# A change to a kernel

A Trainium2 kernel in raw Bass. Each change is traced through the code before it is run; then its result is given, and at the end why.

## The inputs

From the reference program:

~~~python
D_MODEL = 1024
BATCH = 1
SEQ = 512
DEPTH = 2
N_EVEN = (DEPTH + 1) // 2
N_ODD = DEPTH // 2
GDN_HEAD_DIM = 128
GDN_WIDTH = D_MODEL // 2
GDN_HEADS = GDN_WIDTH // GDN_HEAD_DIM
CONV_K = 4
CHUNK = 64
S5_WIDTH = D_MODEL - GDN_WIDTH
S5_GROUP = 16
S5_GROUPS = S5_WIDTH // S5_GROUP
S5_STATE = 64
SB_HEAD_DIM = 128
SB_HEADS = D_MODEL // SB_HEAD_DIM
QBLOCK = 128
FFN_HIDDEN = -(-8 * D_MODEL // (3 * 256)) * 256
EVEN_IN = 4 * GDN_WIDTH + 2 * GDN_HEADS + S5_WIDTH
NORM_EPS = 1e-6
kernel_name = "hybrid_gdn_s5_stickbreak_adaln"
~~~

The reference program's inputs, by name, type and shape:

~~~text
x: float32 [1, 512, 1024]
c: float32 [1, 1024]
ada_w: float32 [2, 1024, 6144]
ada_b: float32 [2, 6144]
norm_mix_w: float32 [2, 1024]
norm_ffn_w: float32 [2, 1024]
ffn_w_in: float32 [2, 1024, 5632]
ffn_w_out: float32 [2, 2816, 1024]
hy_w_in: float32 [1, 1024, 2568]
hy_conv_w: float32 [1, 4, 1536]
hy_a_log: float32 [1, 4]
hy_dt_bias: float32 [1, 4]
hy_head_norm_w: float32 [1, 128]
s5_lam_re: float32 [1, 32, 64]
s5_lam_im: float32 [1, 32, 64]
s5_log_dt: float32 [1, 32]
s5_b_re: float32 [1, 32, 64, 16]
s5_b_im: float32 [1, 32, 64, 16]
s5_c_re: float32 [1, 32, 16, 64]
s5_c_im: float32 [1, 32, 16, 64]
s5_d: float32 [1, 512]
s5_glu_w: float32 [1, 512, 512]
s5_glu_b: float32 [1, 512]
hy_w_out: float32 [1, 1024, 1024]
sb_w_in: float32 [1, 1024, 3072]
sb_w_out: float32 [1, 1024, 1024]
final_norm_w: float32 [1024]
~~~

## The kernel

This version passes the check below. Parts that the changes do not touch are left out, as marked.

~~~python
from contextlib import ExitStack
import numpy as np
import concourse.bass as bass
from concourse import mybir
F32 = mybir.dt.float32
F32R = mybir.dt.float32r
I32 = mybir.dt.int32
ALU = mybir.AluOpType
ACT = mybir.ActivationFunctionType
AX = mybir.AxisListType
P = 128
T = 512
D = 1024
KT = D // P
# ... lines 15 to 17 left out
NH = 4
# ... lines 19 to 26 left out
B_U, B_QKV, B_Z, B_GLU, B_OUT0, B_FF0 = 0, 4, 16, 20, 24, 32
FF_UNITS = 2 * (HALVES[0] + HALVES[1]) + 2 * 16
B_SB = B_FF0 + FF_UNITS
# ... lines 30 to 50 left out
def trunk(nc, x, c, ada_w, ada_b, norm_mix_w, norm_ffn_w, ffn_w_in, ffn_w_out, hy_w_in, hy_conv_w,
# ... lines 52 to 55 left out
    with ctx:
        base = -(-nc.sbuf_base // 64) * 64
        def at(name, offset, shape, dt=F32):
            return nc.alloc_sbuf_tensor_at(name, shape, dt, offset=base + round(offset * KB))
# ... lines 60 to 63 left out
        hn_hi = at("hn_hi", 64, [P, KT, T], F32R)
        hn_lo = at("hn_lo", 80, [P, KT, T], F32R)
        ff_hi = at("ff_hi", 96, [P, 12, T], F32R)
        ff_lo = at("ff_lo", 120, [P, 12, T], F32R)
        ada1_in = [at(f"ada1_in{s}", 144 + 12 * s, [P, 3072]) for s in range(2)]
        ada1_acc = at("ada1_acc", 168, [P, 3072])
# ... lines 70 to 86 left out
        m_pair, u_pair = (t[:, :, :].rearrange("p (i two) m -> p i two m", two=2) for t in (m_in, u_rows))
# ... lines 88 to 94 left out
        pw_re, pw_im = (at(n, 176.25 + 0.5625 * i, [P, SC + 1, PAIRS])
                        for i, n in enumerate(("pw_re", "pw_im")))
        f_co = at("f_co", 177.375, [P, 2, PAIRS])
        y_s5 = at("y_s5", 162, [P, 4, SC, NC])
# ... lines 99 to 104 stand in the diff
            return at(name, offset, [P, NH, TT, P])
        cq, ck, cv = (conv[:, w_, :, :].rearrange("p h (c i) -> p h c i", c=TT) for w_ in range(3))
# ... lines 107 to 122 left out
        out_tok = at("out_tok", 64, [P, TT, D])
# ... lines 124 to 128 left out
        ident, ones, triu, tril, below = (small(n, [P, P])
# ... lines 130 to 133 left out
        S = at("S", 194.5, [P, NH, P])
# ... lines 135 to 166 left out
        CONV, NMIX, NFFN, NFIN, GLUB, HNW = 0, 48, 64, 80, 88, 92
        banks = ctx.enter_context(nc.psum_tensor("banks", [P, 8, T], F32))
        bank = [banks[:, i, :] for i in range(8)]
# ... lines 170 to 172 left out
        def sem(name):
            return ctx.enter_context(nc.semaphore(name))
        raw_in = [sem(f"raw{s}_loaded") for s in range(2)]
        hi_done, lo_done = sem("weights_hi_done"), sem("weights_lo_done")
        block_done, block_free = sem("block_done"), sem("block_free")
# ... lines 178 to 183 left out
        xn_tok, xn_t, xn_done = sem("x_normed"), sem("x_normed_turned"), sem("x_normed_copied")
        ada0_ld = [sem(f"ada0_loaded{s}") for s in range(2)]
# ... lines 186 to 191 stand in the diff
        sq_done, sq_added, ss_done = sem("squares_ready"), sem("squares_added"), sem("mean_square_ready")
        sd_done, diag_done, rb_done = sem("norm_root_ready"), sem("norm_diag_ready"), sem("norm_rows_ready")
# ... lines 194 to 210 left out
        g_done, gc_sum, gc_diff, gates = (sem(n) for n in (
# ... lines 212 to 223 left out
        o_done, o_sq_done, o_root, on_done, mo_hi_done, mo_done = (sem(n) for n in (
# ... lines 225 to 262 left out
        def _(sp):
            def load_slot(n, s, views, first=False):
                if not first:
                    sp.wait_ge(lo_done, n - 1)
                for dst, src in views:
                    sp.dma_start(dst, src).then_inc(raw_in[s], 16)
            def cols(wt, col, k=KT, width=256):
                def views(s):
                    half = k // 2
                    dst = raw[s][:, 0:k * width].rearrange("p (k m) -> p k m", k=k)
                    src = wt[:, bass.ds(col, width)].rearrange("(k p) m -> p k m", p=P)
                    return [(dst[:, 0:half, :], src[:, 0:half, :]), (dst[:, half:k, :], src[:, half:k, :])]
                return views
            def ada0_tile(part, t):
                n = 8 * part + t
                if n >= 18:
                    sp.wait_ge(ada_used, n - 1)
                src = ada_w[0].rearrange("(p t) n -> p t n", t=8)[:, t, part * D:(part + 1) * D]
                sp.dma_start(ada0_in[n % 2][:, :], src).then_inc(ada0_ld[n % 2], 16)
            x_rows = x[0].rearrange("(t p) d -> p t d", p=P)
            for t in range(TT):
                sp.dma_start(x_tok[:, t, :], x_rows[:, t, :]).then_inc(x_in, 16)
            w = hy_w_in[0]
            U0 = 4 * W + 2 * NH
            for g in range(8):
                rows = ada_w[0].rearrange("(p t) n -> p t n", t=8)[:, 2 * (g % 4):2 * (g % 4) + 2, :]
                sp.dma_start(ada_first[g // 2][:, 2 * (g % 2):2 * (g % 2) + 2, :],
                             rows[:, :, (g // 4) * D:(g // 4 + 1) * D]).then_inc(first_ld[g], 16)
# ... lines 291 to 295 left out
            sp.wait_ge(hn_done, KT)
            sp.dma_start(skip[:, :, :].rearrange("p g h -> p (g h)"), s5_d.to_broadcast([GH, W]))\
              .then_inc(skip_in, 16)
            for t in range(4):
                sp.wait_ge(block_free, B_U + t + 1)
# ... lines 301 to 303 left out
            sp.wait_ge(u_out, 64)
# ... lines 305 to 307 left out
            for n in range(5, 8):
                load_slot(n, n % 2, cols(w, 256 * (n - 2))(n % 2))
            sp.wait_ge(v_done, 1)
            for t in range(8):
                ada0_tile(2, t)
                if t % 4 == 3:
                    load_slot(8 + t // 4, t // 4, cols(w, 256 * (6 + t // 4))(t // 4))
            for t in range(2):
                ada0_tile(3, t)
            for t in range(2, 7):
                ada0_tile(3, t)
            sp.wait_ge(k_done, 8)
            sp.wait_ge(skip_done, 1)
            for j in range(1, SC):
                sp.dma_start(m_in[j * GH:(j + 1) * GH, :, j * GH:P],
                             m_in[0:GH, :, 0:P - j * GH]).then_inc(m_done, 16)
            ada0_tile(3, 7)
            for s in range(2):
# ... lines 326 to 350 stand in the diff
                    def in_slots(i):
                        for s in range(2):
                            sp.wait_ge(lo_done, slot + 2 * i + s - 1)
                            dst = raw[s][:, :].rearrange("p (k two m) -> p k two m", k=KT, two=2)
                            for two in range(2):
                                src = ffn_w_in[layer][:, bass.ds(two * F + (first + s) * P + i * 256, P)]
                                sp.dma_start(dst[:, :, two, :], src.rearrange("(k p) m -> p k m", p=P))\
                                  .then_inc(raw_in[s], 16)
                    with sp.Fori(0, n_f // 2) as i:
                        in_slots(i)
                    slot += n_f
                    rows = ffn_w_out[layer][first * P:(first + n_f) * P, :]
                    with sp.Fori(0, 2) as i:
                        for s in range(4):
                            load_slot(slot + 4 * i + s, s % 2,
                                      cols(rows, 512 * i + 128 * s, k=n_f, width=P)(s % 2))
                    slot += 8
                    first += n_f
            ffn(0, 16)
            with sp.Fori(0, 2) as i:
                for pair in range(2):
                    for kind in range(3):
                        s = (3 * pair + kind) % 2
                        load_slot(54 + 6 * i + 3 * pair + kind, s,
                                  cols(sb_w_in[0], kind * D + 256 * pair + 512 * i)(s))
            early, late = sb_w_out[0][0:6 * P, :], sb_w_out[0][6 * P:8 * P, :]
            with sp.Fori(0, 2) as i:
                for s in range(2):
                    load_slot(66 + 2 * i + s, s, cols(early, 512 * i + 256 * s, k=6)(s))
            for s in range(2):
                load_slot(70 + s, s, cols(late, 512 * s, k=2, width=512)(s))
            ffn(1, 72)
            for t in range(TT):
                if t < 3:
                    sp.wait_ge(tok_dve, t + 1)
                else:
                    sp.wait_ge(tok_act, 1)
                sp.dma_start(out[0].rearrange("(t p) d -> p t d", p=P)[:, t, :],
                             out_tok[:, t, :]).then_inc(out_sem, 16)
            sp.wait_ge(out_sem, 16 * TT)
        @block.tensor
        def _(pe):
            def pass3(o, lh, ll, rh, rl, first, last):
# ... lines 394 to 400 stand in the diff
                for k in range(k_tiles):
                    if last_tile is not None and k == k_tiles - 1:
# ... lines 403 to 408 stand in the diff
            def four_blocks(slot, unit, rhs_hi, rhs_lo, k_tiles=KT, first=False):
                for s in range(2):
                    slot_ready(slot + s)
                    for j in range(2):
                        r = 2 * s + j
# ... lines 414 to 420 stand in the diff
                        pe.wait_ge(block_free, unit + two - 3)
                mh, ml = halves_of(whi[0]), halves_of(wlo[0])
                for k in range(KT):
                    pe.wait_ge(hn_done, 8 * n + k + 1)
                    for two in range(2):
                        last = pass3(bank[pair[two]][:, :], mh[:, k, two, :], ml[:, k, two, :], hn_hi[:, k, :],
# ... lines 427 to 439 stand in the diff
                for c_ in range(TT):
                    pe.matmul(bank[6][:, c_:c_ + 1], sq_sum[:, c_ * P:(c_ + 1) * P],
                              ones[:, 0:1], start=False, stop=False)
                pe.wait_ge(sq_done, 8 * n)
                for c_ in range(TT):
                    last = pe.matmul(bank[6][:, c_:c_ + 1], last_sq[:, c_ * P:(c_ + 1) * P],
                                     ones[:, 0:1], start=False, stop=c_ == TT - 1)
# ... lines 447 to 460 stand in the diff
                    for k in range(KT):
                        m = 8 * (part + n) + k
                        last = pe.matmul(bank[b][:, m:m + 1], acc[:, k * P:(k + 1) * P], ones[:, 0:1],
                                         start=True, stop=True)
                last.then_inc(mod_sum, 1)
# ... lines 466 to 470 left out
            def shift_tile(t):
                pe.wait_ge(first_ld[t // 2], 16)
                if t == 0:
                    pe.wait_ge(c_ready, 1)
                    pe.wait_ge(sq_zero, 1)
                    pe.matmul(bank[4][:, 0:KT], ones[:, :], sq_sum[:, 0:KT], start=True, stop=False)
# ... lines 477 to 506 left out
            pe.wait_ge(ada_used, 8)
# ... lines 508 to 538 left out
            def w_turned(first, n):
                pe.wait_ge(wt_done, 2)
                pe.wait_ge(ba_copied, 1)
                for q in range(first, first + n):
# ... lines 543 to 546 left out
                        pe.wait_ge(w_done, q - 2)
                    for r in range(4):
                        i = 4 * (q % 4) + r
# ... lines 550 to 562 stand in the diff
            pe.wait_ge(w_done, 8)
            pe.wait_ge(g_abs, 1)
            pe.wait_ge(u_in, 16 * SC)
            for part in range(2):
                for hb in range(2):
                    b = 4 + 2 * part + hb
                    for r in range(8):
                        for par in range(2):
                            i = 8 * hb + r
                            last = pe.matmul(bank[b][64 * par:64 * par + 64, r * NC:(r + 1) * NC],
                                             w_in[2 * part + hb][:, r, 64 * par:64 * par + 64],
                                             u_rows[:, 2 * i + par, :], start=True, stop=True)
                    last.then_inc(p_sum, 1)
            def squares_summed(w_, heads):
                for hd in heads:
                    pe.wait_ge(qk_sq, NH * w_ + hd + 1)
                    for c_ in range(TT):
                        last = pe.matmul(bank[6 - w_][:, TT * hd + c_:TT * hd + c_ + 1],
                                         tmp_o[hd % 2][:, c_ * P:(c_ + 1) * P], ones[:, 0:1],
                                         start=True, stop=True)
                    last.then_inc(qk_sum, 1)
            def taps():
# ... lines 585 to 589 left out
                pe.wait_ge(block_free, B_QKV + 6)
                for r in range(4):
                    for q, b in enumerate(TAP_BANKS):
                        pe.matmul(bank[b][0:48, r * P:(r + 1) * P], both_re[:, 4 * q + r, :],
                                  v_re[:, 4 * q + r, 0:SC, :], start=True, stop=False)
                    for q, b in enumerate(TAP_BANKS):
# ... lines 596 to 599 left out
            def gate_sums():
# ... lines 601 to 604 left out
                pe.matmul(bank[7][:, 356:372], ones[:, :], gl, start=True, stop=True).then_inc(gc_sum, 1)
            def after_third():
                squares_summed(1, (0, 1))
                gate_sums()
            blocks_then(4, B_QKV + 4, {2: lambda: squares_summed(0, (0, 1))})
# ... lines 610 to 620 stand in the diff
                    pe.wait_ge(drained[q % 4], q // 4)
                for c_ in range(n):
# ... lines 623 to 630 left out
            pe.wait_ge(mod_done, 2)
# ... lines 632 to 675 left out
                mul("d2t", hd, Da, DaT)
            for hd in range(NH):
# ... lines 678 to 683 stand in the diff
                mul("d4t", hd, Db, DbT)
            for hd in range(NH):
                wait_drained(pe, "d4t", hd)
                wait_drained(pe, "x1", hd)
                mul("x2", hd, DaT, X)
# ... lines 689 to 696 stand in the diff
                mul("x3", hd, DbT, X)
            pe.wait_ge(ys_done, 1)
            pe.wait_ge(mod_done, 3)
            four_blocks(10, B_GLU, ys_hi, ys_lo, k_tiles=4)
# ... lines 701 to 732 left out
            for c_ in range(TT):
                for hd in range(NH):
                    if c_ == 0:
# ... lines 736 to 740 left out
                        pe.wait_ge(block_free, B_OUT0)
# ... lines 742 to 747 left out
                for hd in range(NH):
# ... lines 749 to 752 left out
                    if c_ == TT - 1:
                        last.then_inc(o_done, 1)
# ... lines 755 to 770 left out
            for r in range(4):
                if r == 2:
# ... lines 773 to 777 left out
                    slot_ready(13)
# ... lines 779 to 783 left out
            for r in range(4, 8):
                if r % 2 == 0:
                    slot_ready(12 + r // 2)
                mixed(r, s5_half + gdn_half).then_inc(block_done, 1)
            norm(1)
            def to_tokens(k):
                pe.wait_ge(h_scaled, 8 * 4 + k + 1)
                if k >= 2:
                    pe.wait_ge(fin_copied, k - 1)
                for t in range(TT):
# ... lines 794 to 802 stand in the diff
                            pe.wait_ge(block_free, unit + 4 * i + r - 3)
                            mh = whi[s][:, :].rearrange("p (k two m) -> p k two m", k=KT, two=2)
                            ml = wlo[s][:, :].rearrange("p (k two m) -> p k two m", k=KT, two=2)
# ... lines 806 to 816 stand in the diff
                    else:
                        with pe.Fori(0, n_f // 2) as i:
# ... lines 819 to 827 stand in the diff
                            slot_ready(slot + m)
                            pe.wait_ge(block_free, unit + 2 * m - 3)
                            gemm(s, s % 2, 0, ff_hi, ff_lo, n_f, P, units=2,
                                 last_tile=unit if m == 0 else None)
# ... lines 832 to 838 stand in the diff
                            gemm(s, s % 2, 0, ff_hi, ff_lo, n_f, P, units=2,
# ... lines 840 to 846 stand in the diff
                s, unit = (p_ + kind) % 2, B_SB + 6 * p_ + m
                if j == 0:
                    slot_ready(54 + 3 * p_ + kind)
                pe.wait_ge(block_free, unit - 1)
                mh = whi[s][:, :].rearrange("p (k m) -> p k m", k=KT)
                ml = wlo[s][:, :].rearrange("p (k m) -> p k m", k=KT)
                if kind < 2:
                    for k in range(KT):
                        last = pass3(bank[7 - j][:, :], mh[:, k, j * P:(j + 1) * P],
                                     ml[:, k, j * P:(j + 1) * P], hn_hi[:, k, :], hn_lo[:, k, :],
                                     k == 0, k == KT - 1)
                else:
                    for tt in range(2):
                        t0 = (2 * j + tt) * P
                        for k in range(KT):
                            last = pass3(bank[7 - j][:, tt * 256:(tt + 1) * 256],
                                         hn_hi[:, k, t0:t0 + P], hn_lo[:, k, t0:t0 + P],
# ... lines 864 to 867 left out
            def scores(hd):
                if hd % 2 == 0:
                    pe.wait_ge(block_free, B_SB + 3 * hd + 6)
# ... lines 871 to 903 left out
            def first_heads(m, ks=range(6)):
# ... lines 905 to 907 left out
                if 0 in ks:
                    pe.wait_ge(block_free, B_OUT1 + m - 1)
                mh = whi[s][:, 0:1536].rearrange("p (k m) -> p k m", k=6)
                ml = wlo[s][:, 0:1536].rearrange("p (k m) -> p k m", k=6)
                for k in ks:
                    last = pass3(bank[7 - j][:, :], mh[:, k, j * P:(j + 1) * P],
                                 ml[:, k, j * P:(j + 1) * P], ff_hi[:, k, :], ff_lo[:, k, :],
# ... lines 915 to 917 left out
            def last_heads(m):
                s = m // 4
                if m % 4 == 0:
                    slot_ready(70 + s)
# ... lines 922 to 924 left out
                for k in range(2):
                    last = pass3(bank[b][:, :], mh[:, k, c_], ml[:, k, c_], ff_hi[:, 6 + k, :],
                                 ff_lo[:, 6 + k, :], m < 6 and k == 0, k == 1)
                if m % 2 == 0:
# ... lines 929 to 936 stand in the diff
                a, b = 2 * p_, 2 * p_ + 1
                project(p_ + 1, 0)
# ... lines 939 to 982 left out
        def _(act):
# ... lines 984 to 1030 left out
            act.activation(rstd[:, :], ss[:, :], ACT.Sqrt, bias=EPS_C, scale=1.0 / D).then_inc(sd_done, 1)
# ... lines 1032 to 1048 left out
            def hi(n, s, width=2048, first=False):
# ... lines 1050 to 1052 left out
                act.activation(whi[s][:, 0:width], raw[s][:, 0:width], ACT.Copy).then_inc(hi_done, 1)
            def hi_at(n0, i, per, s, width=2048):
                act.wait_ge(raw_in[s], 32 * (n0 // 2 + 1) + 16 * per * i)
                act.wait_ge(block_done, 2 * (n0 - 1) + 2 * per * i)
                act.activation(whi[s][:, 0:width], raw[s][:, 0:width], ACT.Copy).then_inc(hi_done, 1)
# ... lines 1058 to 1064 left out
            def norm(n, shift):
                norm_root(n)
                norm_hi(n, shift)
            def square(value, n, m, i=None):
                at_ = m if i is None else m + 4 * i
                act.wait_ge(block_free, value)
# ... lines 1071 to 1081 left out
            for r in range(4):
                act.wait_ge(block_done, B_U + r + 1)
                act.activation(u_perm[:, r, :, :], perm(bank[r]), ACT.Copy).then_inc(block_free, 1)
# ... lines 1085 to 1088 left out
            def squares(n):
                hd, w_ = n % NH, n // NH
# ... lines 1091 to 1093 left out
                act.activation(tmp_o[hd % 2][:, :], conv[:, w_, hd, :], ACT.Square).then_inc(qk_sq, 1)
            def qkv(i):
# ... lines 1096 to 1101 left out
                def silu(r):
                    act.wait_ge(block_free, B_QKV + 4 * i + r + 1)
# ... lines 1104 to 1152 left out
            act.wait_ge(gc_diff, 1)
# ... lines 1154 to 1177 left out
            for r in range(4):
                act.wait_ge(block_done, B_Z + 4)
                act.activation(z_act[:, r, :], bank[r], ACT.Silu).then_inc(block_free, 1)
# ... lines 1181 to 1198 left out
            for r in range(4):
# ... lines 1200 to 1202 left out
                act.activation(tmp[r % 2][:, :], bank[r], ACT.Sigmoid,
                               bias=vb[:, GLUB + r:GLUB + r + 1]).then_inc(block_free, 1)
# ... lines 1205 to 1214 left out
            for hd in range(NH):
                act.wait_ge(o_done, hd + 1)
# ... lines 1217 to 1231 left out
            def ffn(layer, slot, unit, n):
                act.preload_act_table(ACT.Silu)
                hidden = FT * layer
                for half, n_f in enumerate(HALVES):
                    with act.Fori(0, n_f // 2) as i:
                        for s in range(2):
                            m = hidden + 2 * i + s
                            act.wait_ge(block_done, unit + 4 * i + 2 * s + 1)
# ... lines 1240 to 1244 left out
                    slot, unit, hidden = slot + n_f, unit + 2 * n_f, hidden + n_f
# ... lines 1246 to 1262 left out
                    slot, unit = slot + 8, unit + 16
# ... lines 1264 to 1269 left out
            def projected(p_, m):
# ... lines 1271 to 1273 left out
                if kind < 2:
                    act.activation(sb_qk[:, kind, n + j, :], bank[b], ACT.Copy,
                                   scale=float(P) ** -0.5 if kind == 0 else 1.0).then_inc(block_free, 1)
                else:
                    act.activation(sb_v[:, 2 * j:2 * j + 2, n:n + 2, :],
                                   bank[7 - j].rearrange("p (t h d) -> p t h d", t=2, h=2), ACT.Copy)\
                       .then_inc(block_free, 1)
# ... lines 1281 to 1301 left out
            def out_hi(hd):
                act.wait_ge(sb_o, hd + 1)
                act.activation(ff_hi[:, hd, :], bank[hd % 2], ACT.Copy).then_inc(sbo_hi, 1)
# ... lines 1305 to 1344 left out
            for m in range(KT):
                if m < 2:
                    act.wait_ge(out_added, m + 1)
                else:
                    act.wait_ge(block_free, B_OUT1 + 6 + m - 1)
# ... lines 1350 to 1358 left out
            act.activation(rstd[:, :], ss[:, :], ACT.Sqrt, bias=EPS_C, scale=1.0 / D).then_inc(sd_done, 1)
# ... lines 1360 to 1362 left out
        def _(dve):
# ... lines 1364 to 1401 left out
            def ada0_tile(part, t):
                n = 8 * part + t
                acc = ada0_acc[part % 2]
                if n == 6:
                    dve.wait_ge(c_ready, 1)
                if t == 0 and part % 2 == 0 and part > 0:
                    dve.wait_ge(mod_sum, part // 2)
# ... lines 1409 to 1414 stand in the diff
                if t == 0 or n == 6:
                    TS(acc[:, :], src, c_act[:, t:t + 1], None, MUL).then_inc(ada_used, 7 if n == 6 else 1)
                else:
                    dve.wait_ge(ada_used, n)
                    STT(acc[:, :], src, c_act[:, t:t + 1], acc[:, :], MUL, ADD)\
                        .then_inc(ada_used, 1)
# ... lines 1421 to 1427 stand in the diff
                TTO(sq_sum[:, :], sq_sum[:, :], sq[:, :], ADD).then_inc(sq_added, 1)
            def lo(n, s, width=2048):
                dve.wait_ge(hi_done, n + 1)
                TTO(wlo[s][:, 0:width], raw[s][:, 0:width], whi[s][:, 0:width].bitcast(F32), SUB)\
                    .then_inc(lo_done, 1)
            def lo_half(n, half):
                dve.wait_ge(hi_done, n + 1)
                s, c_ = n % 2, slice(1024 * half, 1024 * half + 1024)
                return TTO(wlo[s][:, c_], raw[s][:, c_], whi[s][:, c_].bitcast(F32), SUB)
            def norm_diag(n):
                dve.wait_ge(sd_done, n + 1)
                step(dve.reciprocal(rstd[:, :], rstd[:, :]))
# ... lines 1440 to 1446 stand in the diff
                    lo_half(slot, 0)
                dve.wait_ge(rb_done, n)
                def scaled(k):
# ... lines 1450 to 1453 left out
                def rest(k):
                    dve.wait_ge(hi_norm, 8 * n + k + 1)
                    STT(hn_lo[:, k, :], tmp[k % 2][:, :], mod[:, shift + k:shift + k + 1],
                        hn_hi[:, k, :].bitcast(F32), ADD, SUB).then_inc(hn_done, 1)
# ... lines 1458 to 1463 left out
                if slot is not None:
                    lo_half(slot, 1).then_inc(lo_done, 1)
            def norm(n, scale_w, shift, slot=None):
                norm_diag(n)
                norm_apply(n, scale_w, shift, slot)
# ... lines 1469 to 1531 left out
            dve.wait_ge(mod_sum, 1)
            TTO(mod[:, 0:8], bank[4][:, 0:KT], ada_bias[:, 0:8], ADD)
            TTO(mod[:, 8:16], bank[7][:, 8:16], ada_bias[:, 8:16], ADD).then_inc(mod_done, 1)
            dve.wait_ge(mod_done, 1)
            step(STT(n_scale[:, :], mod[:, 8:16], 1.0, vb[:, NMIX:NMIX + 8], ADD, MUL))
            dve.wait_ge(xn_done, KT)
            for k in range(KT):
# ... lines 1539 to 1544 left out
                TTO(hn_lo[:, k, :], tmp[k % 2][:, :], hn_hi[:, k, :].bitcast(F32), SUB).then_inc(hn_done, 1)
# ... lines 1546 to 1582 left out
            def conv_block(i, r):
                dve.wait_ge(conv_tap, 4 * i + r + 1)
                for s in range(1, 4):
                    w_ = CONV + 12 * (3 - s) + 4 * i + r
# ... lines 1587 to 1590 left out
                last.then_inc(block_free, 1)
# ... lines 1592 to 1643 left out
            for r in range(1, 4):
                for t in range(2):
                    ada0_tile(3, 2 * (r - 1) + t)
# ... lines 1647 to 1649 left out
            dve.tensor_copy(s_fac[:, :, :], bank[7][:, 356:372].rearrange("p (c n) -> p c n", c=TT))
            TTO(k_fac[:, :, :], bank[7][:, 356:372].rearrange("p (c n) -> p c n", c=TT), gc[:, :, :], SUB)\
# ... lines 1652 to 1658 stand in the diff
            step(TS(k_root[:, :, :].rearrange("p h c -> p (h c)"), bank[5][:, 0:16], EPS, None, ADD))
            step(dve.reciprocal(k_gain[:, :, :], k_root[:, :, :]))
# ... lines 1661 to 1666 stand in the diff
                q, b, _ = gp(name, hd)
                dve.wait_ge(gdn_done, q + 1)
# ... lines 1669 to 1679 left out
            for t in range(2, 4):
                ada0_tile(4, t)
# ... lines 1682 to 1692 left out
            for t in range(4, 6):
                ada0_tile(4, t)
# ... lines 1695 to 1699 left out
            for t in range(6, 8):
                ada0_tile(4, t)
# ... lines 1702 to 1709 left out
                    .then_inc(x0_done, 1)
            def onto(name, dst, op):
# ... lines 1712 to 1731 stand in the diff
            onto("x3", X, ADD)
            for r in range(4):
                dve.wait_ge(block_free, B_GLU + r + 1)
# ... lines 1735 to 1791 left out
            def residual(value, b, gate, m, units=1):
                dve.wait_ge(block_done, value)
                STT(h[:, m, :], bank[b], mod[:, bass.ds(gate + m, 1)], h[:, m, :], MUL, ADD)\
                    .then_inc(block_free, units)
            def residual_blocks(unit, slot, n, gate, banks_of):
                for m in range(KT):
                    residual(unit + m + 1, banks_of[m], gate, m)
                    if m < KT - 1:
# ... lines 1800 to 1805 stand in the diff
                hidden = FT * layer
# ... lines 1807 to 1813 stand in the diff
                            m = hidden + 2 * i + s
                            dve.wait_ge(block_done, unit + 4 * i + 2 * s + 2)
                            dve.wait_ge(gate_act, m + 1)
                            dve.wait_ge(block_free, unit + 4 * i + 2 * s)
# ... lines 1818 to 1820 left out
                            TTO(ff_lo[:, 2 * i + s, :], tmp[1][:, :], ff_hi[:, 2 * i + s, :].bitcast(F32), SUB)\
                                .then_inc(block_free, 2)
                            if with_ada:
                                dve.wait_ge(ada1_ld[s], 64 * half + 16 * i)
                                dve.wait_ge(ada_used, 46 + 8 * half + s + 2 * i)
                                STT(ada1_acc[:, :], ada1_in[s][:, :], c_act[:, bass.ds(i * 2 + (s - 2), 1)],
                                    ada1_acc[:, :], MUL, ADD).then_inc(ada_used, 1)
# ... lines 1828 to 1834 stand in the diff
                            for s in range(4):
                                residual(unit + 8 * i + 2 * s + 2, s, gate, 4 * i + s, units=2)
                                lo(slot + 2 + s + 4 * i, s % 2, n_f * P if s < 2 else 2048)
                    else:
                        for m in range(KT):
                            residual(unit + 2 * m + 2, m % 4, gate, m, units=2)
                            if final:
                                if m >= 2:
                                    dve.wait_ge(fin_t, m - 1)
                                dve.wait_ge(block_free, unit + 2 * m + 2)
# ... lines 1845 to 1848 left out
                            if m < 6 or (layer == 0 and m == 6):
                                lo(slot + 2 + m, m % 2, n_f * P if m < 6 else 2048)
# ... lines 1851 to 1857 stand in the diff
                    dve.wait_ge(sb_lo, hd)
                STT(e_b[:, :], zb[hd % 2][:, :], -1.0, zb[hd % 2][:, :], MUL, MIN).then_inc(sb_abs, 1)
                if between is not None:
                    between()
# ... lines 1862 to 1871 left out
            def out_lo(hd):
                dve.wait_ge(sbo_hi, hd + 1)
                TTO(ff_lo[:, hd, :], bank[hd % 2], ff_hi[:, hd, :].bitcast(F32), SUB).then_inc(sbo_done, 1)
# ... lines 1875 to 1919 left out
            for m in range(KT):
# ... lines 1921 to 1929 left out
                else:
                    last.then_inc(block_free, 1)
# ... lines 1932 to 1947 left out
        def _(pool):
# ... lines 1949 to 1988 left out
            for part, src in enumerate((s5_c_re, s5_c_im)):
                rows = src[0].rearrange("(q g) h p -> (g h) q p", q=4)
                for two in range(2):
                    pool.dma_start(c_raw[:, part, :, 64 * two:64 * two + 64], rows).then_inc(c_raw_in, 16)
# ... lines 1993 to 2061 left out
            for hd in range(NH):
                pool.wait_ge(qd_done, hd + 1)
                wait_drained(pool, "kt", hd)
                pool.tensor_tensor(kd_tok[:, hd, :, :], k_tok[:, hd, :, :], bc(k_fac[:, :, hd], P), MUL)\
                    .then_inc(kd_done, 1)
# ... lines 2067 to 2072 stand in the diff
                        pool.wait_ge(ada_used, 45 + 8 * half + s + 2 * i)
                        pool.wait_ge(block_done, B_FF0)
                        src = ada_w[1].rearrange("(p t) n -> p (t n)", t=8)[
                            :, bass.ds(i * (2 * 6 * D) + (s - 2) * 6 * D + half * 3 * D, 3 * D)]
                        pool.dma_start(ada1_in[s][:, :], src).then_inc(ada1_ld[s], 16)
_INS = ["x", "c", "ada_w", "ada_b", "norm_mix_w", "norm_ffn_w", "ffn_w_in", "ffn_w_out", "hy_w_in",
        "hy_conv_w", "hy_a_log", "hy_dt_bias", "hy_head_norm_w", "s5_lam_re", "s5_lam_im",
        "s5_log_dt", "s5_b_re", "s5_b_im", "s5_c_re", "s5_c_im", "s5_d", "s5_glu_w", "s5_glu_b",
        "hy_w_out", "sb_w_in", "sb_w_out", "final_norm_w"]
# ... lines 2082 to 2095 left out
~~~

## The check

Each version is built for the chip and then run in the instruction-level simulator with its race detector on. The run must end, and the outputs must be finite and agree with the reference within bounds. A version can fail by a data race, a semaphore race, a deadlock, NaN or inf, wrong values, a read of memory that it has not written, or a refusal by the build. The simulator fills memory that was never written with NaN and refuses most reads of bytes that still belong to an earlier tile.

## Change 1, to the kernel above

~~~diff
--- before.py
+++ after.py
@@ -99,6 +99,8 @@
         ys_hi, ys_lo = at("ys_hi", 154, [P, 4, T], F32R), at("ys_lo", 182, [P, 4, T], F32R)
         ada0_in = [at(f"ada0_in{s}", 178 + 4 * s, [P, 1024]) for s in range(2)]
         ada0_acc = [at("ada0_acc0", 186, [P, 1024]), at("ada0_acc1", 194.5, [P, 1024])]
+        gate_in = [at(f"gate_in{s}", o, [P, 4, D]) for s, o in enumerate((96, 138))]
+        gate_acc = at("gate_acc", 112, [P, 1024])
         conv = at("conv", 96, [P, 3, NH, T])
         z_act = at("z_act", 170, [P, NH, T])
         def gdn(name, offset):
@@ -186,6 +188,7 @@
         first_ld = [sem(f"ada_first{g}_loaded") for g in range(8)]
         ba_rows, ba_copied = sem("ba_rows_summed"), sem("ba_rows_copied")
         ada1_ld = [sem(f"ada1_loaded{s}") for s in range(2)]
+        gate_ld = [sem(f"ada_gate{s}_loaded") for s in range(2)]
         both_done = sem("both_groups_ready")
         sq_zero, shift_sum = sem("square_sums_zeroed"), sem("shift_columns_summed")
         ada_used, mod_sum, mod_done = sem("ada_tiles_used"), sem("mod_summed"), sem("mod_ready")
@@ -326,25 +329,24 @@
                 load_slot(10 + s, s, cols(s5_glu_w[0], 256 * s, k=4)(s))
             for t in range(8):
                 ada0_tile(4, t)
-            for t in range(2):
-                ada0_tile(5, t)
             for i in range(SC):
                 if i == 0:
                     for q in range(4):
                         wait_drained(sp, "y", q)
                 sp.dma_start(y_dram[i].rearrange("(g h) c -> h g c", h=GH),
                              u_rows[i * GH:(i + 1) * GH, :, :]).then_inc(y_out, 16)
-            for t in range(2, 4):
-                ada0_tile(5, t)
             sp.wait_ge(y_out, 128)
             for t in range(4):
                 sp.dma_start(y_s5[:, t, :, :],
                              y_dram[:, t * P:(t + 1) * P, :].rearrange("i p c -> p i c")).then_inc(y_in, 16)
-            for t in range(4, 8):
-                ada0_tile(5, t)
-            with sp.Fori(0, 2) as i:
-                for s in range(2):
-                    load_slot(12 + 2 * i + s, s, cols(hy_w_out[0], 512 * i + 256 * s)(s))
+            for s in range(2):
+                load_slot(12 + s, s, cols(hy_w_out[0], 256 * s)(s))
+            sp.wait_ge(o_done, NH)
+            for s in range(2):
+                sp.dma_start(gate_in[s][:, :, :], ada_w[0].rearrange("(p t) n -> p t n", t=8)[
+                    :, 4 * s:4 * s + 4, 5 * D:6 * D]).then_inc(gate_ld[s], 16)
+            for s in range(2):
+                load_slot(14 + s, s, cols(hy_w_out[0], 512 + 256 * s)(s))
             def ffn(layer, slot):
                 first = 0
                 for half, n_f in enumerate(HALVES):
@@ -394,7 +396,10 @@
                 pe.matmul(o, lh, rh, start=first, stop=False)
                 pe.matmul(o, lh, rl, start=False, stop=False)
                 return pe.matmul(o, ll, rh, start=False, stop=last)
-            def gemm(b, s, j, rhs_hi, rhs_lo, k_tiles=KT, width=256, units=1, last_tile=None):
+            def mod_column(b, part, k, acc):
+                return pe.matmul(bank[b][:, 8 * part + k:8 * part + k + 1], acc[:, k * P:(k + 1) * P],
+                                 ones[:, 0:1], start=True, stop=True)
+            def gemm(b, s, j, rhs_hi, rhs_lo, k_tiles=KT, width=256, units=1, last_tile=None, between=None):
                 mh = whi[s][:, 0:k_tiles * width].rearrange("p (k m) -> p k m", k=k_tiles)
                 ml = wlo[s][:, 0:k_tiles * width].rearrange("p (k m) -> p k m", k=k_tiles)
                 c0, c1 = j * P, (j + 1) * P
@@ -403,6 +408,8 @@
                         pe.wait_ge(block_free, last_tile)
                     last = pass3(bank[b][:, :], mh[:, k, c0:c1], ml[:, k, c0:c1],
                                  rhs_hi[:, k, :], rhs_lo[:, k, :], k == 0, k == k_tiles - 1)
+                    if between is not None and k < k_tiles - 1:
+                        between(k)
                 last.then_inc(block_done, units)
             def slot_ready(n):
                 pe.wait_ge(lo_done, n + 1)
@@ -414,7 +421,7 @@
                         if not first:
                             pe.wait_ge(block_free, unit + r - 3)
                         gemm(r, s, j, rhs_hi, rhs_lo, k_tiles)
-            def as_tiles_come(slot, unit, n, pair, halves_of):
+            def as_tiles_come(slot, unit, n, pair, halves_of, between=None):
                 slot_ready(slot)
                 if unit > 0:
                     for two in range(2):
@@ -427,13 +434,9 @@
                                      hn_lo[:, k, :], k == 0, k == KT - 1)
                         if k == KT - 1:
                             last.then_inc(block_done, 1)
+                    if between is not None and k < KT - 1:
+                        between(k)
             def norm(n, mods=()):
-                def mod_columns(part):
-                    for k in range(KT):
-                        last = pe.matmul(bank[3][:, 8 * part + k:8 * part + k + 1],
-                                         ada1_acc[:, (part % 3) * D + k * P:(part % 3) * D + (k + 1) * P],
-                                         ones[:, 0:1], start=True, stop=True)
-                    return last
                 last_sq = sq_two[1] if n == 3 else sq
                 pe.wait_ge(sq_added, 8 * n + 7)
                 pe.matmul(bank[6][:, 0:TT], ones[:, :], bd_lower[:, 15:15 + 16 * TT:16], start=True, stop=False)
@@ -447,14 +450,12 @@
                 last.then_inc(ss_done, 1)
                 if mods:
                     pe.wait_ge(ada_used, 64)
-                    mod_columns(mods[0])
+                for part in mods:
+                    for k in range(KT):
+                        mod_column(3, part, k, ada1_acc[:, (part % 3) * D:(part % 3 + 1) * D])
                 pe.wait_ge(diag_done, n + 1)
                 pe.matmul(bank[6][:, :], ones[:, :], diag[:, :, :].rearrange("p c i -> p (c i)"),
                           start=True, stop=True).then_inc(rb_done, 1)
-                for part in mods[1:]:
-                    last = mod_columns(part)
-                if mods:
-                    last.then_inc(mod_sum, 1)
             def mod_parts(part, accs, n_used, b=7):
                 for n, acc in enumerate(accs):
                     pe.wait_ge(ada_used, n_used[n])
@@ -550,13 +551,13 @@
                         last = pe.transpose(bank[W_BANKS[q % 3]][:, r * P:(r + 1) * P],
                                             src[:, i, :, :].rearrange("p j h -> p (j h)"), ident[:, :])
                     last.then_inc(wt_t_done, 1)
-            def blocks_then(slot, unit, then):
+            def blocks_then(slot, unit, then, inside=None):
                 for s in range(2):
                     slot_ready(slot + s)
                     for j in range(2):
                         r = 2 * s + j
                         pe.wait_ge(block_free, unit + r - 3)
-                        gemm(r, s, j, hn_hi, hn_lo)
+                        gemm(r, s, j, hn_hi, hn_lo, between=inside if r == 3 else None)
                         if r in then:
                             then[r]()
             blocks_then(2, B_QKV, {0: lambda: w_turned(0, 3), 1: after_second, 2: lambda: w_turned(6, 2)})
@@ -610,11 +611,17 @@
             taps()
             pe.wait_ge(k_done, 2)
             blocks_then(6, B_QKV + 8, {0: lambda: squares_summed(0, (2, 3)), 2: after_third})
-            def third_and_fourth_parts():
-                pe.wait_ge(gc_diff, 1)
-                mod_parts(2, ada0_acc, (24, 32))
-            blocks_then(8, B_Z, {0: lambda: squares_summed(1, (2, 3)),
-                                 2: third_and_fourth_parts})
+            def third_and_fourth_parts(k):
+                if 1 <= k < 5:
+                    half, part = (k - 1) % 2, 2 + (k - 1) // 2
+                    if half == 0:
+                        pe.wait_ge(gc_diff, 1)
+                        pe.wait_ge(ada_used, 8 * part + 8)
+                    for m in range(4 * half, 4 * half + 4):
+                        last = mod_column(7, part, m, ada0_acc[part % 2])
+                    if k == 4:
+                        last.then_inc(mod_sum, 1)
+            blocks_then(8, B_Z, {0: lambda: squares_summed(1, (2, 3))}, third_and_fourth_parts)
             def product(name, hd, f, n=TT):
                 q, b, _ = gp(name, hd)
                 if q >= 4:
@@ -678,6 +685,12 @@
                 wait_drained(pe, "d2t", hd)
                 pe.wait_ge(x0_done, hd + 1)
                 mul("x1", hd, DbT, X)
+                if hd == 0:
+                    pe.wait_ge(block_free, B_Z + 4)
+                    pe.wait_ge(ada_used, 40)
+                for k in range(2 * hd, 2 * hd + 2):
+                    last = mod_column(3, 4, k, ada0_acc[0])
+            last.then_inc(mod_sum, 1)
             for hd in range(NH):
                 wait_drained(pe, "d2", hd)
                 mul("d4", hd, DbT, Db)
@@ -689,8 +702,6 @@
             for hd in range(NH):
                 wait_drained(pe, "d4", hd)
                 mul("d8t", hd, Da, DaT)
-            pe.wait_ge(block_free, B_Z + 4)
-            mod_parts(4, ada0_acc, (40, 48), 3)
             for hd in range(NH):
                 wait_drained(pe, "d8t", hd)
                 wait_drained(pe, "x2", hd)
@@ -794,9 +805,22 @@
                     last = pe.transpose(bank[4 + k % 2][:, t * P:(t + 1) * P],
                                         tmp[k % 2][:, t * P:(t + 1) * P], ident[:, :])
                 last.then_inc(fin_t, 1)
+            def gate_part(k):
+                if k == 1:
+                    pe.wait_ge(ada_used, 48)
+                last = mod_column(7, 5, k, gate_acc)
+                if k == KT - 2:
+                    mod_column(7, 5, k + 1, gate_acc).then_inc(mod_sum, 1)
+            def late_parts(first):
+                def column(k):
+                    for n in (first + k,) if k < 10 else (first + k, first + k + 1):
+                        last = mod_column(5, 6 + n // 8, n % 8, ada1_acc[:, (n // 8) * D:(n // 8 + 1) * D])
+                    if n == 23:
+                        last.then_inc(mod_sum, 1)
+                return column
             def ffn(layer, slot, unit, n):
                 for half, n_f in enumerate(HALVES):
-                    def hidden_blocks(i, s):
+                    def hidden_blocks(i, s, between=None):
                         slot_ready(slot + 2 * i + s)
                         for two in range(2):
                             r = 2 * s + two
@@ -806,11 +830,13 @@
                             for k in range(KT):
                                 last = pass3(bank[r][:, :], mh[:, k, two, :], ml[:, k, two, :],
                                              hn_hi[:, k, :], hn_lo[:, k, :], k == 0, k == KT - 1)
+                                if between is not None and two == 1 and k < KT - 1:
+                                    between(k)
                             last.then_inc(block_done, 1)
                     if half == 0:
                         as_tiles_come(slot, unit, n, (0, 1),
                                       lambda w_: w_[:, :].rearrange("p (k two m) -> p k two m", k=KT, two=2))
-                        hidden_blocks(0, 1)
+                        hidden_blocks(0, 1, gate_part if layer == 0 else None)
                         with pe.Fori(1, n_f // 2) as i:
                             for s in range(2):
                                 hidden_blocks(i, s)
@@ -819,9 +845,6 @@
                             for s in range(2):
                                 hidden_blocks(i, s)
                     slot, unit = slot + n_f, unit + 2 * n_f
-                    if layer == 0 and half == 0:
-                        mod_parts(6 + 3 * half, [ada1_acc[:, r * D:(r + 1) * D] for r in range(3)],
-                                  [56 + 8 * half] * 3)
                     if layer == 1 and half == 1:
                         for m in range(KT):
                             s = m % 4
@@ -832,7 +855,20 @@
                             if m > 0:
                                 to_tokens(m - 1)
                         return
-                    with pe.Fori(0, 2) as i:
+                    first = 0
+                    if layer == 0 and half == 0:
+                        for m in range(3):
+                            slot_ready(slot + m)
+                            pe.wait_ge(block_free, unit + 2 * m - 3)
+                            if m == 0:
+                                pe.wait_ge(ada_used, 56)
+                            gemm(m, m % 2, 0, ff_hi, ff_lo, n_f, P, units=2, last_tile=unit if m == 0 else None,
+                                 between=late_parts(12 * m) if m < 2 else None)
+                        slot_ready(slot + 3)
+                        pe.wait_ge(block_free, unit + 3)
+                        gemm(3, 1, 0, ff_hi, ff_lo, n_f, P, units=2)
+                        first = 1
+                    with pe.Fori(first, 2) as i:
                         for s in range(4):
                             slot_ready(slot + 4 * i + s)
                             pe.wait_ge(block_free, unit + 8 * i + 2 * s - 3)
@@ -840,7 +876,7 @@
                                  last_tile=unit if s == 0 else None)
                     slot, unit = slot + 8, unit + 16
             ffn(0, 16, B_FF0, 1)
-            norm(2, mods=(9, 10, 11))
+            norm(2, mods=(9, 10))
             pe.wait_ge(cons_r, 1)
             def project(p_, m):
                 kind, j = m // 2, m % 2
@@ -929,8 +965,13 @@
                     last.then_inc(out_done, 1)
                 else:
                     last.then_inc(block_done, 1)
+            def last_part(k):
+                for m in ((k,) if k < KT - 2 else (k, k + 1)):
+                    last = mod_column(3, 11, m, ada1_acc[:, 2 * D:3 * D])
+                if k == KT - 2:
+                    last.then_inc(mod_sum, 1)
             as_tiles_come(54, B_SB, 2, (7, 5),
-                          lambda w_: w_[:, :].rearrange("p (k two m) -> p k two m", k=KT, two=2))
+                          lambda w_: w_[:, :].rearrange("p (k two m) -> p k two m", k=KT, two=2), last_part)
             for m in range(2, 6):
                 project(0, m)
             for p_ in range(3):
@@ -1409,6 +1450,9 @@
                 if n < 16:
                     dve.wait_ge(first_ld[n // 2], 16)
                     src = ada_first[n // 4][:, n % 4, :]
+                elif part == 5:
+                    dve.wait_ge(gate_ld[t // 4], 16)
+                    src, acc = gate_in[t // 4][:, t % 4, :], gate_acc
                 else:
                     dve.wait_ge(ada0_ld[n % 2], 16 * (n // 2 - 7))
                     src = ada0_in[n % 2][:, :]
@@ -1421,7 +1465,7 @@
             def mod_parts(n, part, parts=2):
                 dve.wait_ge(mod_sum, n + 1)
                 c_ = slice(8 * part, 8 * (part + parts))
-                b = 3 if n in (2, 4) else 7
+                b = {2: 3, 4: 5, 5: 3}.get(n, 7)
                 TTO(mod[:, c_], bank[b][:, c_], ada_bias[:, c_], ADD).then_inc(mod_done, 1)
             def add_square(n, k):
                 dve.wait_ge(sq_done if n else x_done, (8 * (n - 1) + k + 1) if n else k + 1)
@@ -1440,7 +1484,7 @@
                 TTO(diag[:, :, :], ident[:, :].unsqueeze(1).to_broadcast([P, TT, P]), bc(rstd[:, :], P), MUL)\
                     .then_inc(diag_done, 1)
             def norm_apply(n, scale_w, shift, slot=None):
-                dve.wait_ge(mod_done, (1, 3, 4, 5)[n])
+                dve.wait_ge(mod_done, (1, 3, 5, 6)[n])
                 step(STT(n_scale[:, :], mod[:, shift + 8:shift + 16], 1.0, vb[:, scale_w:scale_w + 8],
                          ADD, MUL))
                 if slot is not None:
@@ -1652,7 +1696,6 @@
                 .then_inc(gc_diff, 1)
             for t in range(6, 8):
                 ada0_tile(3, t)
-            mod_parts(1, 2)
             dve.wait_ge(qk_sum, 2 * NH)
             TS(q_eps[:, :, :].rearrange("p h c -> p (h c)"), bank[6][:, 0:16], EPS, P * EPS, ADD, MUL)\
                 .then_inc(q_cols, 1)
@@ -1661,6 +1704,7 @@
             dve.wait_ge(beta_done, 1)
             step(TTO(k_gain[:, :, :], k_gain[:, :, :], beta[:, :, :].rearrange("p c h -> p h c"), MUL))
             TS(k_minus[:, :, :], k_gain[:, :, :], -1.0, None, MUL).then_inc(k_cols, 1)
+            mod_parts(1, 2)
             for t in range(2):
                 ada0_tile(4, t)
             def product(name, hd):
@@ -1712,20 +1756,12 @@
                 for hd in range(NH):
                     src, free = product(name, hd)
                     TTO(dst[:, hd, :, :], dst[:, hd, :, :], src, op).then_inc(free, 1)
-            for t in range(2):
-                ada0_tile(5, t)
             onto("x1", X, ADD)
-            for t in range(2, 4):
-                ada0_tile(5, t)
+            mod_parts(2, 4, 1)
             for hd in range(NH):
                 src, free = product("d4t", hd)
                 dve.tensor_copy(DaT[:, hd, :, :], src).then_inc(free, 1)
-            for t in range(4, 6):
-                ada0_tile(5, t)
             onto("x2", X, ADD)
-            for t in range(6, 8):
-                ada0_tile(5, t)
-            mod_parts(2, 4)
             dve.wait_ge(ys_hi_done, 1)
             TTO(ys_lo[:, :, :], y_s5[:, :, :, :].rearrange("p k j c -> p k (j c)"),
                 ys_hi[:, :, :].bitcast(F32), SUB).then_inc(ys_done, 1)
@@ -1800,6 +1836,9 @@
                         add_square(n, m)
                     if m % 2 and m < KT - 1:
                         lo(slot + 2 + m // 2, (m // 2) % 2)
+                    if m < 4:
+                        for t in range(2 * m, 2 * m + 2):
+                            ada0_tile(5, t)
             residual_blocks(B_OUT0, 12, 1, 16, (4, 5, 6, 7, 0, 1, 2, 3))
             norm(1, NFFN, 24, 17)
             def ffn(layer, slot, unit, n, gate):
@@ -1807,7 +1846,7 @@
                 for half, n_f in enumerate(HALVES):
                     if layer == 0:
                         if half == 1:
-                            dve.wait_ge(mod_sum, 4)
+                            dve.wait_ge(mod_sum, 5)
                         step(dve.memset(ada1_acc[:, :], 0.0))
                     def hidden_tiles(i, with_ada):
                         for s in range(2):
@@ -1828,7 +1867,9 @@
                     ada_steps(dve, layer, n_f, hidden_tiles)
                     slot, unit, hidden = slot + n_f, unit + 2 * n_f, hidden + n_f
                     if layer == 0 and half == 0:
-                        mod_parts(3, 6, 3)
+                        mod_parts(3, 5, 1)
+                        mod_parts(4, 6, 3)
+                        dve.wait_ge(mod_done, 5)
                     final = layer == 1 and half == 1
                     if half == 0:
                         with dve.Fori(0, 2) as i:
@@ -1851,7 +1892,7 @@
                     slot, unit = slot + 8, unit + 16
             ffn(0, 16, B_FF0, 1, 40)
             norm(2, NMIX + 8, 48, 55)
-            mod_parts(4, 9, 3)
+            mod_parts(5, 9, 3)
             def scores(hd, between=None):
                 dve.wait_ge(sbz_done, hd + 1)
                 if hd > 0:
@@ -2067,6 +2108,7 @@
                 pool.wait_ge(kd_done, hd + 1)
                 pool.tensor_tensor(rk_tok[:, hd, :, :], k_tok[:, hd, :, :], bc(gc_exp[:, :, hd], P), MUL)\
                     .then_inc(rk_done, 1)
+            pool.wait_ge(ada_used, 48)
             for half in range(2):
                 with pool.Fori(1, 5) as i:
                     for s in range(2):
~~~

### Trace

1. Hunks in order.
- Buffers `gate_in0/1` at 96 and 138 (16 KB each), `gate_acc` at 112 (4 KB); semaphores `gate_ld[0..1]`.
- SP drops the eight part-5 tiles, loads slots 12 and 13, waits `o_done` for NH, loads both gate tiles, then slots 14 and 15.
- PE gets `mod_column` and `between` hooks in `gemm`, `as_tiles_come` and `blocks_then`; `norm` sums parts 9 and 10 only.
- Parts 2/3 go inside the Z block r=3 (bank 7), part 4 into the x1 loop (bank 3), part 5 into the first FFN blocks (bank 7), parts 6 to 8 into the first output GEMMs (bank 5), part 11 into the first projection (bank 3).
- DVE: `mod_parts` is renumbered with new banks, part-5 tiles move into `residual_blocks`, and mod_done/mod_sum thresholds change.
- Pool waits for `ada_used` 48 before the ada1 loads.

2. `mod_sum` run by hand: part 1 gives 1, parts 2/3 give 2, part 4 gives 3, gate part 4, parts 6-8 give 5, parts 9-11 give 6. DVE calls `mod_parts` with n=1,2,3,4,5 and waits n+1, so 2,3,4,5,6. The bank map gives 7,3,7,5,3, equal to PE's banks. `mod_done` goes 1,2,3,4,5,6. Norm thresholds (1,3,5,6): norm 1 reads parts 3 and 4 (shift 24), present at 3; norm 2 reads 6 and 7, present at 5. The counts agree.

3. Z block: the hook runs for k=1..4. k=1 gives part 2, m 0-3; k=2 gives m 4-7; k=3 and 4 give part 3. Waits are `gc_diff` 1 and `ada_used` 24, 32. Could DVE be reading bank 7? Its copies of columns 356:372 end with the `gc_diff` increment. Could DVE block PE? Tiles (3,6),(3,7) follow `gc_diff` and need no Z block. `mod_parts(1, 2)` now sits after `k_cols`; it precedes `ada0_tile(4,0)`, whose own wait is `mod_sum` 2. PE's `mod_done` 2 wait comes after all its increments for this. `qk_sum` 8 comes from r=0. No cycle among the printed waits.

4. x1 loop: at hd=0 PE waits `block_free` B_Z+4 and `ada_used` 40; then k=0,1 / 2,3 / 4,5 / 6,7 fill columns 32..39 of bank 3. DVE finishes tile (4,7) before `x0_done`, which PE already needs. ACT must drain Z before any product that PE issues after x1; the ACT lines around Z are partly left out, so this stays a small risk. DVE reads after `mod_sum` 3, following its x1 drains. PE rewrites bank 3 in `four_blocks(10, ...)` only after `mod_done` 3. `ys_lo` (182-190) covers `ada0_acc0` (186-190), but `mod_parts(2, 4, 1)` stands before the `ys_lo` write and waits for the columns.

5. Removed SP tiles carried `ada_used` waits of 39 to 46. The y stores keep `wait_drained(sp, "y", q)`, the y loads keep `y_out` 128, and the slot loads keep `lo_done`. Whether a left-out buffer at 162-170 leaned on the old waits is not printed.

6. Gate loads: `conv` covers 96-120, `ff_hi` 96-120, `ff_lo` 120-144, `ada1_in0` 144-156, `ys_hi` 154-162. The first gate tile spans 96-112, the accumulator 112-116, the second tile 138-154. `o_done` NH means PE has finished the recurrence outputs. Any normalised-output buffer placed there is left out. Each DMA is one [P,4,1024] transfer from matching source axes, with 16 on its own semaphore.

7. Can SP's order hang? Slots 12 and 13 are loaded before the `o_done` wait. Slot 14 waits `lo_done` 13, slot 15 waits 14. DVE at m=0 needs only `gate_ld[0]`, issued before slot 14. At m=1 it runs `lo(14)`, then tiles 2,3; m=3 runs `lo(15)`, then tiles 6,7, the second gate tile having come in from m=2. PE r=4 needs slot 14, which does not depend on r=4. `ada_used` goes 40 to 48, with t=0 using TS to initialise `gate_acc`. That chain ends without a cycle.

8. `gate_part(0)` issues a column before the `if k == 1` wait on 48. Is `gate_acc` read too early? PE has already passed `pe.wait_ge(hn_done, 8 * n + k + 1)` with n=1 up to 16. Those increments are attached to DVE instructions after all part-5 tiles. The Trainium skill's PSUM page describes VectorE's queue as strict FIFO, and its VectorE page says a next op normally starts only after the pipe empties, while warning that a dependent read needs a semaphore; here PE does wait on a semaphore, of a far later DVE instruction. So k=0 is ordered, and the late wait is merely odd. k=6 issues columns 6 and 7, completing eight.

9. Overwrites of the gate memory: `ff_hi` tiles 8,9 (112-116) need i=4 blocks, after PE's columns. `gate_in` was read by DVE before norm 1. `ada1_in0` overlaps 144-154, and its old first wait was 47; the added Pool wait for 48 closes it. Bank 7 was last read by residual m=3, before norm 1.

10. Output GEMMs: first half n_f=12, slot 28. Hook k=0..10: m=0 covers n 0..9 then 10,11; m=1 covers 12..21, then 22,23 with the increment. `ada_used` 56 is 48+8. DVE blocks on `mod_sum` 5 before any residual, so PE must reach m=1 without one: m=0 and 1 wait `block_free` unit-3, unit-1 and `last_tile` unit, all given by hidden tiles. Slots 28 and 29 must be split before the residuals, since those split only from slot+2, which is 30. m=2 waits unit+1, met by residual 0 (+2); m=3 waits unit+3. `Fori(1, 2)` then takes slots 32..35 with unit+5 onward, as before. The half-1 memset waits `mod_sum` 5, so the columns are read first.

11. Part 11: bank 3, columns 88..95, reads `ada1_acc[2D:3D]` during k=0..6 of the slot-54 block. Residual 7 of bank 3 ended before `sq_done` 16, which norm 2 waits for. DVE finishes `norm(2)` before its `mod_sum` 6 wait, so no cycle. ACT's projected outputs follow block_done of k=7, after these reads. A left-out writer over 168-180 that waited on the old `mod_sum` 5 would now be early; none is printed.

12. Operands: every new matmul is fp32 by `ones[:, 0:1]` into PSUM, as elsewhere. Interleaved `start=True` columns lie in banks other than the open accumulation group (3/7, 3/7, 0 or 1/5, 7 or 5/3). The skill's PSUM page confines a first matmul's clearing to its own bank, so open sums survive.

13. Weighing: no fault is established. The riskiest new access is the 138-154 gate tile. On its later side, `pool.wait_ge(ada_used, 48)` closes it against the `ada1_in0` loads; on its earlier side, `sp.wait_ge(o_done, NH)` does, as far as the printed layout shows. The forecast is a pass, with a data race on an unprinted overlay as the leading alternative.

Verdict before the run: it passes the check (chance of passing: 75 in 100).

### Result

The version passed the check. It also gave the right result on a Trainium2 chip.

## Why change 1 passed

A near version failed with a data race:

~~~text
RaceCondition: Single-core race (core 0)
READ(mod_167) without proper synchronization with prior op WRITE(mod_167) which is DVE instruction #479, but this READ is only synchronized with DVE instructions through #478.
Prior Instruction I-8224 : DVE TensorTensor wait:S[mod_summed]>=4 out=[dt.float32@mod_167_set+40:[[96, 128], [1, 8]]] in=[dt.float32@banks_set+3624:[[4096, 128], [1, 8]], dt.float32@ada_bias_166_set+40:[[96, 128], [1, 8]]] op=AluOpType.add  update:S[mod_ready]++1
[cut]
~~~

From that version to this one:

~~~diff
--- before.py
+++ after.py
@@ -1870,4 +1870,5 @@
                         mod_parts(3, 5, 1)
                         mod_parts(4, 6, 3)
+                        dve.wait_ge(mod_done, 5)
                     final = layer == 1 and half == 1
                     if half == 0:
~~~

The most fragile place is the feed-forward gate, part 5 of `mod`. Before the change `mod_parts(2, 4)` wrote parts 4 and 5, and norm 1 waited for `mod_done` 3, so every later `mod[:, bass.ds(gate + m, 1)]` with gate 40 was ordered. Now `mod_parts(2, 4, 1)` writes part 4 alone. Columns 40 to 47 come from `mod_parts(3, 5, 1)` just before the residuals on the same engine.

`mod_parts(3, 5, 1)` raises `mod_done` to 4 and `mod_parts(4, 6, 3)` to 5. The added `dve.wait_ge(mod_done, 5)` therefore covers both writes. The near version lacks only that line. Its message names the write: `S[mod_summed]>=4`, output `mod_167_set+40`, eight columns, input at 3624 = 7 × 512 + 40, bank 7. The reader is cut off; it is likely the first residual's scalar operand.

The deciding rule is in the message, which counts the read as synchronised only through DVE #478, and in the Trainium skill's VectorE page: program order and the DRAIN do not make a same-engine read-after-write safe. That page also says one intervening DVE op removed the stale read; `mod_parts(4, 6, 3)` intervenes, so harm on a chip in the near version is doubtful and not run.

The trace in hindsight. Steps 2 and 10 cover the `mod_sum` and `mod_done` sequences and the order of slots and banks, while step 13 weighs mainly the overlay of the 138-154 gate tile, taken from steps 6 and 9. The central risk was missed: step 2 checks `mod_done` only at the norms, and step 10 stops at "DVE blocks on `mod_sum` 5 before any residual". That orders PE's sums before the DVE add, not the add's write of `mod` before the residual's read. `dve.wait_ge(mod_done, 5)` is never examined. Steps 3, 4, 5, 6 and 11 leaned on left-out lines, and step 10's n_f=12 on an unprinted `HALVES`; the pass settles the overlay and Z-drain doubts for the checker, and the chip gave the right result.

To carry over. When a value's computation moves to just before its use on the Vector engine, list every reader of those columns and find a wait or an explicit drain that covers the writer's own completion; the wait that orders the writer's inputs does not serve.
